# A change to a kernel

A Trainium2 kernel in Tile. Each change is traced through the code before it is run; then its result is given, and at the end why.

## The inputs

From the reference program:

~~~python
D_MODEL = 1024
BATCH = 1
SEQ = 256
DEPTH = 1
D_MIX = 512
N_BRANCH = 3
GLA_HEADS = 4
GLA_DK = 64
GLA_DV = 128
GLA_RANK = 16
GLA_TAU = 16.0
GLA_CHUNK = 64
POOL_WINDOWS = (2, 4, 8, 16)
POOL_GROUPS = 4
POOL_GC = D_MIX // POOL_GROUPS
MOBA_HEADS = 8
MOBA_DH = D_MIX // MOBA_HEADS
MOBA_BLOCK = 256
MOBA_TOPK = 3
MOBA_QBLOCK = 128
D_FF = -(-8 * D_MODEL // (3 * 256)) * 256
EPS = 1e-6
NEG = -1e30
IN_SIZES = (GLA_HEADS * GLA_DK, GLA_HEADS * GLA_DK, GLA_HEADS * GLA_DV, GLA_RANK,
            GLA_HEADS * GLA_DV, D_MIX, D_MIX, D_MIX, D_MIX, N_BRANCH * D_MODEL)
D_IN = sum(IN_SIZES)
CHUNK = 64
NEG_BIG = -1e30
HG_HEADS = 8
HG_DK = 128
HG_DV = 128
HG_QK = HG_HEADS * HG_DK
HG_W = HG_HEADS * HG_DV
ML_HEADS = 4
ML_DQK = 128
ML_DV = 256
ML_CONV = 4
ML_QK = ML_HEADS * ML_DQK
ML_W = ML_HEADS * ML_DV
MB_HEADS = 16
MB_P = 64
MB_GROUPS = 4
MB_N = 128
MB_CONV = 4
MB_W = MB_HEADS * MB_P
MB_CONV_DIM = MB_W + 2 * MB_GROUPS * MB_N
D_FF_2 = 2816
FFN_CONV = 3
def setup_inputs(seed=0):
    out = dict(first_inputs(seed))
    for name, value in second_inputs(seed + 1).items():
        if name != "x":
            out[name + "_2"] = value
    return out
def setup_inputs(seed=0):
    import zlib
    import numpy as np
    out = dict(_drawn_inputs(seed))
    spreads = {}
    factors = {'hg_norm_g_2': 7.161,
     'ml_conv_b_2': 8.0,
     'ml_norm_g_2': 7.109,
     'mb_conv_b_2': 6.664,
     'mb_d_2': 4.949,
     'mb_norm_g_2': 3.735,
     'ffn_conv_b_2': 6.475,
     'norm2_g_2': 5.228}
    for name, (base, spread) in spreads.items():
        noise = np.random.default_rng([zlib.crc32(name.encode()), seed]).standard_normal(out[name].shape)
        drawn = base * np.exp(spread * noise) if base else spread * noise
        out[name] = jnp.asarray(drawn.astype(out[name].dtype))
    for name, factor in factors.items():
        out[name] = (out[name] * factor).astype(out[name].dtype)
    return out
~~~

## The kernel

This version passes the check below. Parts that the changes do not touch are left out, as marked.

~~~python
from contextlib import ExitStack
import numpy as np
import concourse.bass as bass
import concourse.tile as tile
from concourse import mybir
F32 = mybir.dt.float32
F32R = mybir.dt.float32r
U32 = mybir.dt.uint32
I32 = mybir.dt.int32
AF = mybir.ActivationFunctionType
ALU = mybir.AluOpType
AX = mybir.AxisListType
T = 256
D = 1024
KT = 8
DFF = 2816
FT = DFF // 128
EPS = 1e-6
NEG = -1e30
LV = (1, 2, 4, 8, 16)
KB = {8: 6, 16: 8, 256: 3, 384: 4, 512: 3}
WBUF = dict(wr=2, wh=3, wl=3)
NBIG = 10
BW = 2112
PP = 4
MOBA_H = 8
NPOW = 1
CUTS = lambda n: (4, 4)
NFIRST = 3
N2 = 3
FIRSTCUT = {2: 4, 3: 2}
WARM = 42
AH0 = 4
FN = 0
MID = [("mv", 0), ("qk", 0), ("mv", 1), ("qk", 1), ("mv", 2), ("qk", 2), ("mv", 3), ("qk", 3), ("mo", 0), ("mo", 1), ("mo", 2), ("mo", 3), ("xbc", 0), ("xbc", 1), ("xbc", 2), ("xbc", 3), ("xbc", 4), ("z", 0), ("xbc", 5), ("z", 1), ("xbc", 6), ("z", 2), ("xbc", 7), ("z", 3)]
MID_ML = ("xbc", 0)
# ... lines 37 to 66 left out
CONST, CONST_OFF, ALIBI = _const_arrays()
def _vec_list(i):
    f = np.float32
    def ch(a):
        a = np.asarray(a).reshape(-1)
        return a.reshape(-1, 128).T
    def taps(a):
        a = np.asarray(a)
        a = a.reshape(a.shape[-2], -1, 128)
        return a.transpose(2, 1, 0).reshape(128, -1)
# ... lines 77 to 99 left out
VEC_W = dict(gla_b_g=2, gla_norm=1,
# ... lines 101 to 103 left out
VEC_OFF = {}
# ... lines 105 to 108 left out
VEC_N = _at
# ... lines 110 to 112 left out
PW = 2144
WW = 2176
PIECES = []
PIECE_AT = {}
def _add(key, mat, k0, nk, c0, nc):
    PIECE_AT[key] = len(PIECES)
    PIECES.append((mat, k0, nk, c0, nc))
def _plan():
    def src(blk, name):
        return ("w_in", IN1[name]) if blk == "1" else ("w_in_2", IN2[name])
    def cm(blk, name, js):
        mat, c0 = src(blk, name)
        for j in js:
            _add((blk + name, j), mat, 0, 8, c0 + 256 * j, 256)
    def tm(blk, name, js):
        mat, c0 = src(blk, name)
        for j in js:
            _add((blk + name, j), mat, 4 * (j % 2), 4, c0 + 512 * (j // 2), 512)
    def tail(blk, wo, fg, fu, up0, wd):
        for j in range(4):
            _add((blk + "wo", j), wo, 4 * (j % 2), 4, 512 * (j // 2), 512)
        for j in range(11):
            _add((blk + "fg", j), fg, 0, 8, 256 * j, 256)
            _add((blk + "fu", j), fu, 0, 8, up0 + 256 * j, 256)
        for j in range(2):
            for s in range(6):
                _add((blk + "wd", j, s), wd, 4 * s, min(4, FT - 4 * s), 512 * j, 512)
# ... lines 140 to 167 left out
BIG = {PIECE_AT[k] for b in "12" for k in ((b + "wo", 3), (b + "fg", 0), (b + "fu", 0))} | {PIECE_AT["2hi", 0]}
# ... lines 169 to 175 left out
    for n, (mat, k0, nk, c0, nc) in enumerate(PIECES):
# ... lines 177 to 195 left out
class Prog:
    def __init__(self, ctx, tc, A):
        self.tc, self.nc, self.A = tc, tc.nc, A
        e = ctx.enter_context
        self.cp = e(tc.tile_pool(name="cp", bufs=1))
        self.wp = e(tc.tile_pool(name="wp", bufs=3))
        e(tc.tile_pool(name="pd", bufs=1)).tile([128, 48], F32, name="padw")
        self.big = e(tc.tile_pool(name="big", bufs=NBIG))
        self.hp = e(tc.tile_pool(name="hp", bufs=1))
        self.wk = e(tc.tile_pool(name="wk", bufs=2))
        self.pp = e(tc.tile_pool(name="pp", bufs=PP, space=bass.MemoryType.PSUM))
        self.dp = e(tc.tile_pool(name="dp", bufs=1, space=bass.MemoryType.DRAM))
        self.mx = e(tc.tile_pool(name="mx", bufs=8 - PP, space=bass.MemoryType.PSUM))
# ... lines 209 to 214 left out
    def urgent(self, f, *a):
        with self.tc.high_priority():
            return f(*a)
    def name(self, s="t"):
        self.n += 1
        return f"{s}{self.n}"
    def b8(self, dt=F32, w=2048):
        return self.big.tile([128, BW], dt, tag="b8", name=self.name("b"))[:, :w]
    def w1(self, w=256):
        return self.wk.tile([128, w], F32, tag=f"k{w}", name=self.name("k"), bufs=KB[w])
    def hold(self):
        return self.wk.tile([128, 512], F32, tag="hold", name=self.name("hold"), bufs=2)
    def ps(self):
        return self.mx.tile([128, 512], F32, tag="mx", name=self.name("m"))
    def pps(self):
        return self.pp.tile([128, 512], F32, tag="pp", name=self.name("pp"))
    def v(self, name, j=0, n=1):
        o, w = VEC_OFF[name]
        return self.vec[:, o + j:o + j + n]
    def c(self, name):
        o, w = CONST_OFF[name]
        return self.const[:, o:o + w]
    def act(self, out, in_, func=AF.Copy, **k):
        return self.nc.scalar.activation(out=out, in_=in_, func=func, **k)
    def tt(self, out, a, b, op):
        return self.nc.vector.tensor_tensor(out=out, in0=a, in1=b, op=op)
    def stt(self, out, a, s, b, op0, op1):
        return self.nc.vector.scalar_tensor_tensor(out=out, in0=a, scalar=s, in1=b, op0=op0, op1=op1)
    def ts(self, out, a, s1, s2, op0, op1=None):
        if op1 is None:
            return self.nc.vector.tensor_scalar(out, a, s1, None, op0=op0)
        return self.nc.vector.tensor_scalar(out, a, s1, s2, op0=op0, op1=op1)
    def mm(self, out, lhsT, rhs, start=True, stop=True):
        return self.nc.tensor.matmul(out, lhsT=lhsT, rhs=rhs, start=start, stop=stop)
    def split(self, src, hi, lo, scale=None):
        self.act(hi, src, AF.Copy, scale=1.0 if scale is None else scale)
        if scale is None:
            self.tt(lo, src, hi.bitcast(F32), ALU.subtract)
        else:
            self.stt(lo, src, scale, hi.bitcast(F32), ALU.mult, ALU.subtract)
    def tick(self):
        for f in self.pend:
            f()
        self.pend = []
        for g in list(self.bg):
            if next(g, self) is self:
                self.bg.remove(g)
    def drain(self, gens=None):
        for g in list(self.bg) if gens is None else gens:
            for _ in g:
                pass
            if g in self.bg:
                self.bg.remove(g)
    def start(self, *gens):
        def run():
            for g in gens:
                yield from g
        g = run()
        self.bg.append(g)
        return g
    def setup(self):
        nc, A = self.nc, self.A
        self.x = self.cp.tile([128, 2, D], F32, name="x")
        self.const = self.cp.tile([128, CONST.shape[1]], F32, name="const")
        self.vec = self.cp.tile([128, VEC_N], F32, name="vecs")
        self.wg2 = self.cp.tile([16, 256], F32, name="wg2")
        self.mhalf = self.cp.tile([128, 16], F32, name="mhalf")
        self.warm = self.wk.tile([128, 1024], mybir.dt.bfloat16, tag="junk", name="warm", bufs=1)[:, :128]
        self.nc.vector.memset(self.warm, 0.0)
        self.nc.vector.memset(self.mhalf, -0.5)
        self.ones = self.cp.tile([128, 128], F32, name="ones")
        self.nc.vector.memset(self.ones, 1.0)
        self.sg = self.cp.tile([128, 16], F32, name="sgain")
        self.ident = self.c("ident")
        self.cp.tile([128, 16], F32, name="pad")
    def load_first(self):
        nc, A = self.nc, self.A
        xg = self.b8(w=KT + KT * T)
        self.pre, self.xt = xg[:, :KT], xg[:, KT:].rearrange("p (k t) -> p k t", k=KT)
        xt = self.xt
        xh, xl = self.r8()
        bufs = [self.buffers(0), self.buffers(1)]
        cols = [slice(512 * k, 512 * k + 512) for k in range(4)]
        def load_w(k, q):
            q.dma_start(out=bufs[k // 4][0][:, cols[k % 4]], in_=A["w"][k // 4, :, cols[k % 4]])
        for k in range(KT):
            s = slice(KT + T * k if k else 0, KT + T * k + T)
            nc.sync.dma_start(out=xg[:, s], in_=A["xt"][:, s])
            load_w(k, nc.sync if k > 1 else nc.scalar)
        self.act(self.sg[:, 12:13], self.mhalf[:, 0:1], AF.Square)
        ps = self.ps()
        for _ in range(WARM):
            self.mm(ps[:, :128], self.warm, self.warm)
        self.fetched = 2
        y = [self.pps() for _ in range(2)]
        for k in range(KT):
            raw, hi, lo = bufs[k // 4]
            c = cols[k % 4]
            g = self.pre[:, k:k + 1]
            if k:
                self.act(xh[:, k], xt[:, k], scale=g)
            else:
                self.ts(xh[:, k], xt[:, k], g, None, ALU.mult)
            self.act(hi[:, c], raw[:, c])
            self.stt(xl[:, k], xt[:, k], g, xh[:, k].bitcast(F32), ALU.mult, ALU.subtract)
            self.tt(lo[:, c], raw[:, c], hi[:, c].bitcast(F32), ALU.subtract)
            for i, (a, w) in enumerate(((xh, hi), (xl, hi), (xh, lo))):
                for t in range(2):
                    self.mm(y[t], a[:, k, 128 * t:128 * t + 128], w[:, c], start=k == 0 and i == 0,
                            stop=k == KT - 1 and i == 2)
        self.fetch(4)
        for t in range(2):
            nc.sync.dma_start(out=self.x[:, t], in_=A["x"][128 * t:128 * t + 128])
        nc.sync.dma_start(out=self.const, in_=A["const"])
        self.fetch(5)
        nc.sync.dma_start(out=self.vec, in_=A["vec"])
        nc.sync.dma_start(out=self.wg2, in_=A["wg2"])
        return xh, xl, y
    def load_consts(self):
        self.ts(self.sg[:, 0:1], self.v("gla_norm"), 0.5, None, ALU.mult)
        self.ts(self.sg[:, 1:2], self.v("hg_norm"), 0.5, None, ALU.mult)
        self.ts(self.sg[:, 2:4], self.v("ml_norm", 0, 2), 0.5, None, ALU.mult)
        self.ts(self.sg[:, 4:12], self.v("mb_norm", 0, 8), 0.25, None, ALU.mult)
    def load_gains(self, j, n):
        g = self.b8(w=n * D)
        self.nc.gpsimd.dma_start(out=g, in_=self.A["gains"][:, D * j:D * (j + n)].to_broadcast([128, n * D]))
        return [g[:, D * i:D * i + D] for i in range(n)]
    def buffers(self, n):
        raw = self.wp.tile([128, PW], F32, tag="wr", name=f"wr{n}", bufs=WBUF["wr"])
        if n in BIG:
            return raw, self.b8(F32R), self.b8(F32R)
        return (raw, *(self.wp.tile([128, WW], F32R, tag=g, name=f"{g}{n}", bufs=WBUF[g]) for g in ("wh", "wl")))
    def fetch(self, upto):
        while self.fetched < min(upto, len(PIECES)):
            n = self.fetched
            mat, k0, nk, c0, ncol = PIECES[n]
            w = nk * ncol
            raw, hi, lo = self.buffers(n)
            cut = lambda m: [(w * i // m, w * (i + 1) // m) for i in range(m)]
            for a, b in cut(FIRSTCUT.get(n, 1)):
                self.nc.sync.dma_start(out=raw[:, a:b], in_=self.A["w"][n, :, a:b])
            hc, lc = CUTS(n)
            for a, b in cut(hc):
                self.act(hi[:, a:b], raw[:, a:b])
            for a, b in cut(lc):
                self.tt(lo[:, a:b], raw[:, a:b], hi[:, a:b].bitcast(F32), ALU.subtract)
            self.split_w[n] = tuple(t[:, :w].rearrange("p (k c) -> p k c", k=nk) for t in (hi, lo))
            self.fetched += 1
    def piece(self, key, ahead=2):
        n = PIECE_AT[key]
        self.fetch(n + 1 + ahead)
        return self.split_w.pop(n)
    def three(self, out, pairs, start=True, stop=True, low=0):
        n = len(pairs)
        k = 0
        for i in (0, 1, 2) if low == 0 else (0, 2, 1):
            for (ah, al), (bh, bl) in pairs:
                a, b = ((ah, bh), (ah, bl), (al, bh))[i]
                self.mm(out, a, b, start=start and k == 0, stop=stop and k == 3 * n - 1)
                k += 1
    def mm_tm(self, out, X, t, w, k0=0, start=True, stop=True):
        s = slice(128 * t, 128 * t + 128)
        self.three(out, [((X[0][:, k0 + k, s], X[1][:, k0 + k, s]), (w[0][:, k], w[1][:, k]))
                         for k in range(w[0].shape[1])], start, stop, 1)
    def proj_cm(self, key, X, done):
        wh, wl = self.piece(key)
        nk, ncol = wh.shape[1], wh.shape[2]
        xh, xl = X
        for c0 in range(0, ncol // 128, 2):
            ps = self.pps().rearrange("p (c t) -> p c t", c=2)
            for c in range(2):
                s = slice(128 * (c0 + c), 128 * (c0 + c + 1))
                self.three(ps[:, c], [((wh[:, k, s], wl[:, k, s]), (xh[:, k], xl[:, k])) for k in range(nk)])
            done(ps, c0)
        self.tick()
    def proj_tm(self, name, j, X, done):
        if j % 2 == 0:
            self.open[name] = [self.pps() for _ in range(2)]
        w = self.piece((name, j))
        for t in range(2):
            self.mm_tm(self.open[name][t], X, t, w, 4 * (j % 2), j % 2 == 0, j % 2 == 1)
        if j % 2:
            done(self.open.pop(name), slice(256 * j - 256, 256 * j + 256))
        self.tick()
    def proj_tm_all(self, key, X, done):
        w = self.piece(key)
        n = w[0].shape[2]
        ps = [self.pps()[:, :n] for _ in range(2)]
        for t in range(2):
            self.mm_tm(ps[t], X, t, w)
        done(ps)
        self.tick()
    def rsq(self, src, mul, total=False):
        n = src.shape[1]
        if total:
            s = self.w1(16)
# ... lines 411 to 425 left out
    def square_sum(self, src, out):
        w = src.shape[1]
        junk = self.wk.tile([128, 512], F32, tag="junk", name=self.name("junk"), bufs=1)
        self.nc.scalar.activation(out=junk[:, :w], in_=src, func=AF.Square, accum_out=out)
    def to_km(self, src, gain, t, hi, lo, scale=None):
        n = src.shape[1] // 128
        one = gain.shape[1] == 1
        s = slice(128 * t, 128 * t + 128)
        parts = []
        for q in range(0, n, 4):
            part = src[:, 128 * q:128 * q + 512]
            if scale is not None:
                hn = self.w1(512)
                if q:
                    self.act(hn, part, scale=scale)
                else:
                    self.ts(hn, part, scale, None, ALU.mult)
                part = hn
            parts.append(part)
        def stage():
            banks = []
            for part in parts:
                ps = self.ps().rearrange("p (k t) -> p k t", k=4)
                for k in range(4):
                    self.nc.tensor.transpose(ps[:, k], part[:, 128 * k:128 * k + 128], self.ident)
                banks.append(ps)
            for b, ps in enumerate(banks):
                q = 4 * b
                if one:
                    self.split(ps, hi[:, q:q + 4, s], lo[:, q:q + 4, s], scale=gain)
                else:
                    for k in range(4):
                        self.split(ps[:, k], hi[:, q + k, s], lo[:, q + k, s], scale=gain[:, q + k:q + k + 1])
        return stage
    def mean_square(self, src, out):
        junk = self.wk.tile([128, 512], F32, tag="junk", name=self.name("junk"), bufs=1)
        self.nc.scalar.activation(out=junk[:, :src.shape[1]], in_=src, func=AF.Square, scale=D ** -0.5, accum_out=out)
    def power(self, a):
        r = self.w1(16)[:, :1]
        self.nc.gpsimd.tensor_tensor(out=r, in0=a, in1=self.mhalf[:, :1], op=ALU.pow)
        return r
    def x_rstd(self, t):
        ss = self.w1(8)
        for q in range(2):
            self.mean_square(self.x[:, t, 512 * q:512 * q + 512], ss[:, q:q + 1])
        self.ts(ss[:, 2:3], ss[:, 1:2], ss[:, 0:1], EPS, ALU.add, ALU.add)
        return self.power(ss[:, 2:3])
    def first_h(self, r, rb, h):
        yield
        ps = self.ps()
        for t in range(2):
            d = self.w1()
            self.ts(d[:, :128], self.ident, r[t], None, ALU.mult)
            self.mm(ps[:, 128 * t:128 * t + 128], self.ones, d[:, :128])
        self.act(rb, ps[:, :T])
        for k in range(0, KT, 2):
            x = self.xt[:, k:k + 2]
            self.tt(x, x, rb[:, None, :].to_broadcast([128, 2, T]), ALU.mult)
            for i in (k, k + 1):
                self.split(self.xt[:, i], h[0][:, i], h[1][:, i], scale=self.pre[:, i:i + 1])
            yield
    def post_norm(self, t, yg, a):
        r = self.power(a)
        for q in range(2):
            s = slice(512 * q, 512 * q + 512)
            self.stt(self.x[:, t, s], yg[:, s], r, self.x[:, t, s], ALU.mult, ALU.add)
    def pre_half(self, t, q, buf, gain, ss):
        s = slice(512 * q, 512 * q + 512)
        self.mean_square(self.x[:, t, s], ss[:, q:q + 1])
        self.tt(buf[:, s], self.x[:, t, s], gain[:, s], ALU.mult)
    def pre_norm(self, t, buf, ss, h):
        self.ts(ss[:, 2:3], ss[:, 1:2], ss[:, 0:1], EPS, ALU.add, ALU.add)
        r = self.power(ss[:, 2:3])
        self.ts(buf[:, 0:512], buf[:, 0:512], r, None, ALU.mult)
        self.act(buf[:, 512:1024], buf[:, 512:1024], scale=r)
        s = slice(128 * t, 128 * t + 128)
        def stage():
            for q in (0, 4):
                ps = self.ps().rearrange("p (k t) -> p k t", k=4)
                for k in range(4):
                    self.nc.tensor.transpose(ps[:, k], buf[:, 128 * (q + k):128 * (q + k) + 128], self.ident)
                self.split(ps, h[0][:, q:q + 4, s], h[1][:, q:q + 4, s])
        return stage
    def new_h(self):
        def one(nm):
            t = self.hp.tile([128, 2048], F32R, tag=nm, name=self.name(nm), bufs=1)
            return t.rearrange("p (k t) -> p k t", k=KT)
        return one("hhi"), one("hlo")
    def new_at(self, n):
        at = []
        for _ in range(n):
            a = self.b8()[:, :1536].rearrange("p (h c) -> p h c", h=4)
            self.nc.gpsimd.memset(a, 0.0)
            at.append(a)
        return at
    def r8(self, n=8):
        if n == 4:
            a = self.b8(F32R).rearrange("p (s k t) -> p s k t", s=2, k=4)
            return a[:, 0], a[:, 1]
        return tuple(self.b8(F32R).rearrange("p (k t) -> p k t", k=n) for _ in range(2))
    def decay_levels(self, order, where, per, Q, K, Fd, at, tots):
        nc = self.nc
        nh = len(order)
        lv = self.c("lvl").rearrange("p (l c) -> p l c", l=6)
        av = self.hold()[:, :64 * nh].rearrange("p (g c) -> p g c", c=32)
        fl = lambda a: a.rearrange("p c t -> p (c t)")
        def banks(n, width, body):
            for s0 in range(0, nh, n):
                pv = self.ps()[:, :2 * n * width].rearrange("p (g c) -> p g c", c=width)
                for i in range(n):
                    body(pv, i, *where(order[s0 + i]))
                yield s0, pv
        def small(q):
            def body(pv, i, p, c):
                for t in range(2):
                    for j in range(4):
                        s = slice(128 * t + 32 * j, 128 * t + 32 * j + 32)
                        self.mm(pv[32 * j:32 * j + 32, 2 * i + t], K[p, c, s], q[p, c, s])
            return banks(per, 32, body)
# ... lines 545 to 558 left out
                def body(pv, i, p, c):
                    for t in range(2):
                        for b in range(2):
                            s = 128 * t + 64 * b
                            self.mm(pv[64 * b:64 * b + 32, 2 * i + t], K[p, c, s:s + 32], Q[p, c, s + 32:s + 64])
# ... lines 564 to 567 left out
                def body(pv, i, p, c):
                    for t in range(2):
                        s = 128 * t
                        self.mm(pv[0:64, 2 * i + t], K[p, c, s:s + 64], Q[p, c, s + 64:s + 128])
# ... lines 572 to 575 left out
                def body(pv, i, p, c):
                    self.mm(wide(pv)[:, i], K[p, c, 0:128], Q[p, c, 128:256])
# ... lines 578 to 595 left out
    def place(self, at, s0, p0, np_, c0, src):
        k, n = src.shape[1] // 2, src.shape[2]
        d = at[s0 // 4][p0:p0 + np_, s0 % 4:s0 % 4 + k].rearrange("p h (b c) -> p h b c", b=3)
        self.act(d[:, :, 0:3:2, c0:c0 + n], src.rearrange("p (h b) c -> p h b c", b=2))
# ... lines 600 to 627 left out
    def silu2(self, out, src):
        w = 1
        for n in src.shape[1:]:
            w *= n
        th = self.w1(512 if w > 256 else 256)[:, :w]
        t3 = th if len(src.shape) == 2 else th.rearrange("p (a b) -> p a b", a=src.shape[1])
        self.act(t3, src, AF.Tanh, scale=0.5)
        self.stt(out, t3, 1.0, src, ALU.add, ALU.mult)
    def silu_tm(self, dst):
        def done(ps, c):
            for t in range(2):
                self.silu2(dst[:, t, c], ps[t])
        return done
# ... lines 641 to 670 left out
        def turn(c):
            turned[c] = []
            for s in prob.pop(c):
                tp = self.ps()
                for j in range(3):
                    nc.tensor.transpose(tp[:, 128 * j:128 * j + 128], s[:, 128 * j:128 * j + 128], self.ident)
                pt = self.w1(384)
                self.act(pt, tp[:, :384])
                turned[c].append(pt)
        def values(c):
            pts = turned.pop(c)
            po = self.ps()
            for t, o, ts in ((0, slice(0, 256), slice(0, 256)), (1, slice(128, 256), slice(256, 384))):
                for i, p in enumerate(rows):
                    h = 2 * c + i
                    self.mm(po[p, o], v[:, t, 64 * h:64 * h + 64], pts[i][:, ts], start=t == 0, stop=t == 1)
            self.split(po[:, :T], OH[:, c], OL[:, c])
# ... lines 688 to 702 left out
        src, lag = u, 1
# ... lines 704 to 724 left out
        ps = self.ps()
# ... lines 726 to 736 left out
    def gates(self, b, gkey, h):
        G = self.b8().rearrange("p (k t) -> p k t", k=8)
        for j in range(4):
            self.proj_cm((gkey, 4 * b + j), h,
                         lambda ps, c0, j=j: self.act(G[:, 2 * j:2 * j + 2], ps, AF.Tanh, scale=0.5))
        return G
    def branch(self, G, nm, Y, mixed=None):
        first = self.mix is None
        if first:
            self.mix = self.b8().rearrange("p (k t) -> p k t", k=8)
        per = 4 if Y[0].shape[1] == 4 else 2
        def done(ps, c0, j):
            n = per * j + c0
            acc = self.mix[:, n:n + 2]
            if first:
                self.stt(acc, G[:, n:n + 2], 1.0, ps, ALU.add, ALU.mult)
            else:
                t3 = self.w1(512).rearrange("p (a b) -> p a b", a=2)
                self.stt(t3, G[:, n:n + 2], 1.0, ps, ALU.add, ALU.mult)
                self.tt(acc, acc, t3, ALU.add)
            if mixed:
                self.split(acc, mixed[0][:, n:n + 2], mixed[1][:, n:n + 2], scale=0.5)
        for j in range(8 // per):
            self.proj_cm((nm, j), Y, lambda ps, c0, j=j: done(ps, c0, j))
    def out_tiles(self, key, M, half, chain):
        w, y = {}, {}
        def go(j, t):
            q, last = j // 2, j % 2 == 1
            if j not in w:
                w[j] = self.piece((key, j), ahead=AH0 if j == 0 else 0)
            if not last:
                y[t, q] = self.pps()
            self.mm_tm(y[t, q], M, t, w[j], 4 * last, not last, last)
            if last:
                half(t, q, y[t, q])
        for j in range(4):
            go(j, 0)
        stage = self.urgent(chain, 0)
        self.fetch(self.fetched + FN)
        for j in range(4):
            if j == 3:
                stage()
            go(j, 1)
        return lambda: self.urgent(chain, 1)
    def down_tiles(self, key, f, half, chain):
        for j in range(2):
            w, stage = {}, None
            y = [self.pps() for _ in range(2)]
            todo = [(s, t) for s in range(6 if j == 0 else 3) for t in range(2)]
            if j:
                todo += [(s, t) for t in range(2) for s in range(3, 6)]
            for s, t in todo:
                if stage and s == 5:
                    stage()
                k0 = 4 * s
                if s not in w:
                    w[s] = self.piece((key, j, s), ahead=2 if j == 0 or s < 3 else 5 - s)
                nk = w[s][0].shape[1]
                self.three(y[t], [((f[k0 + k][0][:, 128 * t:128 * t + 128], f[k0 + k][1][:, 128 * t:128 * t + 128]),
                                   (w[s][0][:, k], w[s][1][:, k])) for k in range(nk)], s == 0, s == 5, 1)
                if s == 5:
                    half(t, j, y[t])
                    if j and t == 0:
                        stage = self.urgent(chain, 0)
                        self.fetch(self.fetched + 1)
        return lambda: self.urgent(chain, 1)
    def first_tm(self, keys, h, psum, done, rest):
        w = {}
        for t in range(2):
            for i, k in enumerate(keys):
                if t == 0:
                    w[k] = self.piece(k, ahead=0)
                ps, k0 = psum(k, t)
                self.mm_tm(ps, h, t, w[k], k0, k0 == 0, k0 + w[k][0].shape[1] == KT)
                for f in self.pend:
                    f()
                s = done(k, t, ps)
                self.pend = [s] if s else []
                if t == 0 and i == 0:
                    stage = rest()
            if t == 0:
                stage()
    def turn(self, store, k, t, ps):
        s = self.w1()
        self.act(s, ps)
        def stage():
            if t == 0:
                store[k] = self.ps().rearrange("p (c t) -> p c t", c=2)
            for c in range(2):
                self.nc.tensor.transpose(store[k][:, c, 128 * t:128 * t + 128], s[:, 128 * c:128 * c + 128],
                                         self.ident)
        return stage
    def ffn(self, blk, h, gate, up, rest):
        f, st, got = [], {}, {}
        keys = [(blk + "fg", 0), (blk + "fu", 0), (blk + "fg", 1), (blk + "fu", 1)][:NFIRST]
        ps = {}
        def psum(k, t):
            if t == 0:
                ps[k] = self.pps()
            return ps[k][:, T * t:T * t + T], 0
        self.first_tm(keys, h, psum, lambda k, t, ps: self.turn(st, k, t, ps), rest)
        def pair(j):
            t = self.w1(512)
            self.tt(t.rearrange("p (a b) -> p a b", a=2), got.pop(("fg", j)), got.pop(("fu", j)), ALU.mult)
            if len(f) % 8 == 0:
                self.fcur = (self.b8(F32R), self.b8(F32R))
            o = 256 * (len(f) % 8)
            hi, lo = self.fcur[0][:, o:o + 512], self.fcur[1][:, o:o + 512]
            self.split(t, hi, lo)
            for c in range(2):
                f.append((hi[:, 256 * c:256 * c + 256], lo[:, 256 * c:256 * c + 256]))
        def late():
            for n, k in enumerate(keys):
                kind, j = k[0][1:], k[1]
                got[kind, j] = (gate, up)[n % 2](st[k], j)
                if n % 2:
                    pair(j)
# ... lines 854 to 858 left out
                def done(ps, c0):
                    self.tick()
                    got[kind, j] = ev(ps, j)
# ... lines 862 to 865 left out
    def block1(self, xg):
# ... lines 867 to 871 left out
        r = [self.cp.tile([128, 1], F32, name=f"r0_{t}") for t in range(2)]
        def ev_v(dst):
            def done(ps, c):
                for t in range(2):
                    self.act(dst[:, t, c], ps[t], scale=r[t])
            return done
# ... lines 878 to 886 left out
        def ev_mq(ps, j):
            for c in range(2):
                self.stt(mq[:, 2 * j + c], ps[:, c], self.const[:, o + 2 * j + c:o + 2 * j + c + 1], rb, ALU.mult, ALU.mult)
# ... lines 890 to 905 left out
        gt = self.wk.tile([128, 2, 16], F32, tag="g1", name="g1", bufs=1)
        def ev_gr(ps, j):
            for t in range(2):
                if j:
                    self.act(gt[:, t], ps[t][:, 248:264])
                    self.silu2(gr[:, t, 264:512], ps[t][:, :248])
                else:
                    self.silu2(gr[:, t, 0:264], ps[t])
        self.proj_tm_all(("1gr", 1), h, lambda ps: ev_gr(ps, 1))
        gd = self.start(self.gla_decay(gt, Fd))
        self.proj_tm_all(("1gr", 0), h, lambda ps: ev_gr(ps, 0))
        self.proj_cm(("1gq", 0), h, lambda ps, c0: self.act(GQ, ps, scale=0.125))
        self.proj_cm(("1gk", 0), h, lambda ps, c0: self.act(GK, ps))
        self.drain([gd])
        wh = lambda hh: (slice(64 * (hh % 2), 64 * (hh % 2) + 64), hh // 2)
        order = (0, 2, 1, 3)
        gla = self.start(
# ... lines 923 to 927 left out
        G = self.gates(2, "1gt", h)
# ... lines 929 to 932 left out
        G = self.gates(1, "1gt", h)
        self.drain([pool])
        self.branch(G, "1brb", yb)
        G = self.gates(0, "1gt", h)
# ... lines 937 to 939 left out
        post, pre = self.load_gains(0, 2)
        h = self.new_h()
        buf = self.b8().rearrange("p (t c) -> p t c", t=2)
        ss = [[self.w1(8) for _ in range(2)] for _ in range(2)]
        def half(t, q, y):
            s = slice(512 * q, 512 * q + 512)
            self.mean_square(y, ss[t][0][:, q:q + 1])
            self.tt(buf[:, t, s], y, post[:, s], ALU.mult)
        def chain(t):
            a = ss[t][0]
            self.ts(a[:, 2:3], a[:, 1:2], a[:, 0:1], EPS, ALU.add, ALU.add)
            self.post_norm(t, buf[:, t], a[:, 2:3])
            for q in range(2):
                self.pre_half(t, q, buf[:, t], pre, ss[t][1])
            return self.pre_norm(t, buf[:, t], ss[t][1], h)
        def gate(ps, j):
            s3 = self.w1(512).rearrange("p (a b) -> p a b", a=2)
            self.act(s3, ps, AF.Silu)
            return s3
        rest = self.out_tiles("1wo", mixed, half, chain)
        f = self.ffn("1", h, gate, lambda ps, j: ps, rest)
        post1, pre1 = self.load_gains(2, 2)
        h = self.new_h()
        buf1 = self.b8().rearrange("p (t c) -> p t c", t=2)
        ss1 = [[self.w1(8) for _ in range(2)] for _ in range(2)]
        def half1(t, q, y):
            s = slice(512 * q, 512 * q + 512)
            self.mean_square(y, ss1[t][0][:, q:q + 1])
            self.tt(buf1[:, t, s], y, post1[:, s], ALU.mult)
        def chain(t):
            a = ss1[t][0]
            self.ts(a[:, 2:3], a[:, 1:2], a[:, 0:1], EPS, ALU.add, ALU.add)
            self.post_norm(t, buf1[:, t], a[:, 2:3])
            for q in range(2):
                self.pre_half(t, q, buf1[:, t], pre1, ss1[t][1])
            return self.pre_norm(t, buf1[:, t], ss1[t][1], h)
        return h, self.down_tiles("1wd", f, half1, chain)
    def conv(self, out, ps, wname, bname, ch, taps):
        w = lambda k: self.v(wname, taps * ch + k)
        self.act(out, ps, AF.Identity, scale=w(taps - 1), bias=self.v(bname, ch))
        for d in range(1, taps):
            self.stt(out[:, d:], ps[:, :T - d], w(taps - 1 - d), out[:, d:], ALU.mult, ALU.add)
    def conv_silu(self, out, ps, wname, bname, ch0, taps):
        u3 = self.w1(512).rearrange("p (a b) -> p a b", a=2)
        for c in range(2):
            self.conv(u3[:, c], ps[:, c], wname, bname, ch0 + c, taps)
        self.silu2(out, u3)
    def lb_consts(self):
        lbt = self.wk.tile([128, 6, 8], F32, tag="lb", name="lbt", bufs=1)
# ... lines 989 to 999 left out
    def rows(self, rt):
        nc = self.nc
        ps = self.ps()[:, :T]
# ... lines 1003 to 1006 left out
        self.act(x, ps, AF.Identity, bias=self.v("rows", 0))
# ... lines 1008 to 1010 left out
        R = self.wk.tile([128, T], F32, tag="rowR", name="rowR", bufs=1)
        nc.vector.memset(R, 0.0)
        one = self.ones[0:16, 0:1].to_broadcast([16, T])
        row = lambda n: self.wk.tile([n, T], F32, tag="rowt", name=self.name("rowt"), bufs=3)
# ... lines 1015 to 1025 left out
        al = self.wk.tile([16, 2], F32, tag="rowa", name="rowa", bufs=1)
# ... lines 1027 to 1036 left out
        cols = self.wk.tile([128, 2, 128], F32, tag="rowc", name="rowc", bufs=1)
# ... lines 1038 to 1041 left out
        em = self.wk.tile([128, 8], F32, tag="rowe", name="rowe", bufs=1)
# ... lines 1043 to 1045 left out
    def store_rows(self, name, src):
        d = self.dp.tile([src.shape[0], T + 128], F32, name=name)
        self.nc.gpsimd.dma_start(out=d[:, 0:T], in_=src)
        self.nc.gpsimd.dma_start(out=d[:, T:], in_=src[:, 128:T])
        return d
    def row_bc(self, d, j):
        w = self.w1(384)
        self.nc.gpsimd.dma_start(out=w, in_=d[j:j + 1, :].to_broadcast([128, T + 128]))
        return w
    def causal_w(self, w, col):
        msk = self.c("cmask")
        for i, (a, b) in enumerate(((0, 256), (256, 384))):
            self.stt(w[:, a:b], w[:, a:b], self.rcols[:, i, col:col + 1], msk[:, a:b], ALU.add, ALU.min)
        self.act(w, w, AF.Exp)
        return w
    def mlstm(self, q, k, v, SO, Y):
        nc = self.nc
        dn = self.wk.tile([128, 5, 8], F32, tag="mdn", name="mdn", bufs=1)
        prob = {}
        bc = {h: self.row_bc(self.row_ml, h) for h in range(2)}
        def scores(h):
            w = self.causal_w(bc.pop(h), h)
            st = self.ps()
            self.mm(st[:, 0:256], k[:, h, 0:128], q[:, h, 0:256])
            self.mm(st[:, 256:384], k[:, h, 128:256], q[:, h, 128:256])
            self.stt(w, st[:, :384], 0.25 * 128 ** -0.5, w, ALU.mult, ALU.mult)
            prob[h] = w
# ... lines 1073 to 1111 left out
    def ssd(self, xs, Bm, Cm, SZ, Y):
# ... lines 1113 to 1128 left out
        ss = self.wk.tile([128, 8], F32, tag="sss", name="sss", bufs=1)
        cb, ms, py = {}, {}, {}
        def weights(h):
            g = h // 4
            if h % 4 == 0:
                cb[g] = self.ps()
                self.mm(cb[g][:, 0:256], Bm[:, g, 0:128], Cm[:, g, 0:256])
                self.mm(cb[g][:, 256:384], Bm[:, g, 128:256], Cm[:, g, 128:256])
            w = self.causal_w(bc.pop(h), 64 + h)
            self.stt(w, w, 0.25, cb[g][:, :384], ALU.mult, ALU.mult)
            ms[h] = w
# ... lines 1140 to 1175 left out
    def block2(self, h, rest):
# ... lines 1177 to 1179 left out
        self.ml_gain = self.cp.tile([128, 8], F32, name="mlg")
        self.ts(self.ml_gain.rearrange("p (h e) -> p h e", e=2), self.v("ml_norm", 0, 2)[:, None, :].to_broadcast([128, 4, 2]),
                0.5, None, ALU.mult)
        V = tm(self.b8())
        keys = [("2hi", j) for j in range(N2)]
        V_ps = {}
        def psum(k, t):
            j = k[1]
            if j % 2 == 0:
                V_ps[j // 2, t] = self.pps()
            return V_ps[j // 2, t], 4 * (j % 2)
        def ev_i(k, t, ps):
            if k[1] % 2:
                self.act(V[:, t, 256 * k[1] - 256:256 * k[1] + 256], ps)
# ... lines 1194 to 1198 left out
        def ev_f(ps, c0, j):
            th = self.w1(512)
            self.act(th.rearrange("p (a b) -> p a b", a=2), ps, AF.Tanh, scale=0.5)
            for c in range(2):
                n = 2 * j + c
                lb = lambda i: self.lb[:, i, n:n + 1]
                a = th[:, T * c:T * c + T]
                self.ts(Fd[:, n], a, lb(1), lb(2), ALU.mult, ALU.add)
                self.ts(K[:, n], a, lb(4), lb(3), ALU.mult, ALU.add)
# ... lines 1208 to 1211 left out
        SG = tm(self.b8())
# ... lines 1213 to 1218 left out
        rt = self.wk.tile([128, 2, 128], F32, tag="rowc", name="rowg", bufs=1)
        self.nc.gpsimd.memset(rt, 0.0)
        def ev_hg(ps, j):
            for t in range(2):
                if j:
                    for o, c, n in ((0, 244, 4), (32, 248, 4), (64, 252, 16)):
                        self.act(rt[:, t, o:o + n], ps[t][:, c:c + n])
                    self.silu2(SG[:, t, 780:1024], ps[t][:, :244])
                else:
                    self.silu2(SG[:, t, 512:780], ps[t])
# ... lines 1229 to 1231 left out
        MV = self.b8(w=2056).rearrange("p (t h c) -> p t h c", t=2, h=4)
        self.nc.gpsimd.memset(MV[:, :, :, 256:257], 1.0)
        SO = tm(self.b8())
        qk = eight(self.b8())
        xs, bcm, SZ, mlstm = [], [], [], None
# ... lines 1237 to 1261 left out
        xs, bcm, SZ = xs[0], bcm[0], SZ[0]
# ... lines 1263 to 1265 left out
        G = self.gates(0, "2gt", h)
        self.branch(G, "2brh", yh)
        G = self.gates(1, "2gt", h)
        self.branch(G, "2brm", ym)
        G = self.gates(2, "2gt", h)
# ... lines 1271 to 1274 left out
        h = self.new_h()
        buf = self.b8().rearrange("p (t c) -> p t c", t=2)
        ss = [self.w1(8) for _ in range(2)]
        def half(t, q, y):
            xs = self.x[:, t, 512 * q:512 * q + 512]
            self.tt(xs, xs, y, ALU.add)
            self.pre_half(t, q, buf[:, t], pre, ss[t])
        rest = self.out_tiles("2wo", mixed, half, lambda t: self.pre_norm(t, buf[:, t], ss[t], h))
        def ev(ps, n0):
            s3 = self.w1(512).rearrange("p (a b) -> p a b", a=2)
            for c in range(2):
                self.conv(s3[:, c], ps[:, c], "ffn_conv_w", "ffn_conv_b", n0 + c, 3)
            return s3
        def gate(ps, j):
            s3 = ev(ps, 2 * j)
            self.act(s3, s3, AF.Silu)
            return s3
        f = self.ffn("2", h, gate, lambda ps, j: ev(ps, FT + 2 * j), rest)
        return f
    def final(self, f, out):
        g, = self.load_gains(5, 1)
        buf = self.b8().rearrange("p (t c) -> p t c", t=2)
        ss = [self.w1(8) for _ in range(2)]
        def half(t, q, ps):
            s = slice(512 * q, 512 * q + 512)
            xs = self.x[:, t, s]
            self.tt(xs, xs, ps, ALU.add)
            self.pre_half(t, q, buf[:, t], g, ss[t])
        def chain(t):
            a, s = ss[t], slice(128 * t, 128 * t + 128)
            self.ts(a[:, 2:3], a[:, 1:2], a[:, 0:1], EPS, ALU.add, ALU.add)
            r = self.power(a[:, 2:3])
            self.ts(buf[:, t, 0:512], buf[:, t, 0:512], r, None, ALU.mult)
            self.act(buf[:, t, 512:1024], buf[:, t, 512:1024], scale=r)
            self.nc.sync.dma_start(out=out[s, 0:512], in_=buf[:, t, 0:512])
            self.nc.scalar.dma_start(out=out[s, 512:1024], in_=buf[:, t, 512:1024])
            return lambda: None
        self.down_tiles("2wd", f, half, chain)()
    def run(self, out):
        self.setup()
        xg = self.load_first()
        h, rest = self.block1(xg)
        f = self.block2(h, rest)
        self.final(f, out)
def kernel(**inputs):
    import concourse.bacc as bacc
    from concourse.bass_utils import run_bass_kernel_spmd
    arrays = pack(inputs)
    nc = bacc.Bacc("TRN2", target_bir_lowering=False, num_devices=1)
    aps = {k: nc.dram_tensor(k, a.shape, mybir.dt.from_np(a.dtype), kind="ExternalInput").ap()
           for k, a in arrays.items()}
    out = nc.dram_tensor("out", (T, D), F32, kind="ExternalOutput").ap()
    with tile.TileContext(nc) as tc, ExitStack() as ctx:
        Prog(ctx, tc, aps).run(out)
    r = run_bass_kernel_spmd(nc, [arrays], core_ids=[0])
    return r.results[0]["out"].reshape(1, T, D)
~~~

## The check

Each version is built for the chip and then run in the instruction-level simulator with its race detector on. The run must end, and the outputs must be finite and agree with the reference within bounds. A version can fail by a data race, a semaphore race, a deadlock, NaN or inf, wrong values, a read of memory that it has not written, or a refusal by the build. The simulator fills memory that was never written with NaN and refuses most reads of bytes that still belong to an earlier tile. Tile gives a tile its slot at its first write; tiles of one tag take their slots in the order in which the code first writes them, while other ready work may be reordered; a deadlock over slots is found when the kernel is built. The race detector takes semaphore waits and drains, with what follows from them, as order. Queue order serves between TensorE's matmuls and transposes, except in the row-tile case below; on another engine it does not order a compute instruction's write after an earlier compute instruction's read, whatever the distance. It also counts as data races, when nothing orders them, two engines on one PSUM bank and 32-partition quadrant, reads included; two matmuls from different row tiles of one tiling mode into one bank and quadrant; and two Pool instructions in which different Q7 cores both read or both write the same 16 partitions, the cores being counted from each operand's start partition. A wait on an engine's compute instruction covers its earlier compute instructions. Most reads of SBUF or PSUM bytes last written under another tensor's name are refused, padding included.

## Change 1, to the kernel above

~~~diff
--- before.py
+++ after.py
@@ -364,18 +364,20 @@
         n = PIECE_AT[key]
         self.fetch(n + 1 + ahead)
         return self.split_w.pop(n)
-    def three(self, out, pairs, start=True, stop=True, low=0):
+    def three(self, out, pairs, start=True, stop=True, low=0, between=None):
         n = len(pairs)
         k = 0
-        for i in (0, 1, 2) if low == 0 else (0, 2, 1):
+        for n3, i in enumerate((0, 1, 2) if low == 0 else (0, 2, 1)):
+            if n3 == 2 and between:
+                between()
             for (ah, al), (bh, bl) in pairs:
                 a, b = ((ah, bh), (ah, bl), (al, bh))[i]
                 self.mm(out, a, b, start=start and k == 0, stop=stop and k == 3 * n - 1)
                 k += 1
-    def mm_tm(self, out, X, t, w, k0=0, start=True, stop=True):
+    def mm_tm(self, out, X, t, w, k0=0, start=True, stop=True, between=None):
         s = slice(128 * t, 128 * t + 128)
         self.three(out, [((X[0][:, k0 + k, s], X[1][:, k0 + k, s]), (w[0][:, k], w[1][:, k]))
-                         for k in range(w[0].shape[1])], start, stop, 1)
+                         for k in range(w[0].shape[1])], start, stop, 1, between)
     def proj_cm(self, key, X, done):
         wh, wl = self.piece(key)
         nk, ncol = wh.shape[1], wh.shape[2]
@@ -460,16 +462,19 @@
     def mean_square(self, src, out):
         junk = self.wk.tile([128, 512], F32, tag="junk", name=self.name("junk"), bufs=1)
         self.nc.scalar.activation(out=junk[:, :src.shape[1]], in_=src, func=AF.Square, scale=D ** -0.5, accum_out=out)
-    def power(self, a):
+    def part(self, src, ss, q):
+        self.mean_square(src, ss[:, q:q + 1])
+        if q == 0:
+            self.ts(ss[:, 2:3], ss[:, 0:1], EPS, None, ALU.add)
+    def power(self, ss, last=1):
         r = self.w1(16)[:, :1]
-        self.nc.gpsimd.tensor_tensor(out=r, in0=a, in1=self.mhalf[:, :1], op=ALU.pow)
+        self.nc.gpsimd.scalar_tensor_tensor(out=r, in0=ss[:, last:last + 1], scalar=ss[:, 2:3], in1=self.mhalf[:, :1], op0=ALU.add, op1=ALU.pow)
         return r
     def x_rstd(self, t):
         ss = self.w1(8)
         for q in range(2):
-            self.mean_square(self.x[:, t, 512 * q:512 * q + 512], ss[:, q:q + 1])
-        self.ts(ss[:, 2:3], ss[:, 1:2], ss[:, 0:1], EPS, ALU.add, ALU.add)
-        return self.power(ss[:, 2:3])
+            self.part(self.x[:, t, 512 * q:512 * q + 512], ss, q)
+        return self.power(ss)
     def first_h(self, r, rb, h):
         yield
         ps = self.ps()
@@ -484,18 +489,17 @@
             for i in (k, k + 1):
                 self.split(self.xt[:, i], h[0][:, i], h[1][:, i], scale=self.pre[:, i:i + 1])
             yield
-    def post_norm(self, t, yg, a):
-        r = self.power(a)
+    def post_norm(self, t, yg, ss):
+        r = self.power(ss)
         for q in range(2):
             s = slice(512 * q, 512 * q + 512)
             self.stt(self.x[:, t, s], yg[:, s], r, self.x[:, t, s], ALU.mult, ALU.add)
     def pre_half(self, t, q, buf, gain, ss):
         s = slice(512 * q, 512 * q + 512)
-        self.mean_square(self.x[:, t, s], ss[:, q:q + 1])
+        self.part(self.x[:, t, s], ss, q)
         self.tt(buf[:, s], self.x[:, t, s], gain[:, s], ALU.mult)
     def pre_norm(self, t, buf, ss, h):
-        self.ts(ss[:, 2:3], ss[:, 1:2], ss[:, 0:1], EPS, ALU.add, ALU.add)
-        r = self.power(ss[:, 2:3])
+        r = self.power(ss)
         self.ts(buf[:, 0:512], buf[:, 0:512], r, None, ALU.mult)
         self.act(buf[:, 512:1024], buf[:, 512:1024], scale=r)
         s = slice(128 * t, 128 * t + 128)
@@ -778,22 +782,35 @@
                 stage()
             go(j, 1)
         return lambda: self.urgent(chain, 1)
-    def down_tiles(self, key, f, half, chain):
+    def down_tiles(self, key, f, half, chain, narrow=False):
         for j in range(2):
             w, stage = {}, None
             y = [self.pps() for _ in range(2)]
             todo = [(s, t) for s in range(6 if j == 0 else 3) for t in range(2)]
             if j:
                 todo += [(s, t) for t in range(2) for s in range(3, 6)]
+            def go(s, t, ks, cs=slice(0, 512)):
+                x = lambda k, i: f[4 * s + k][i][:, 128 * t:128 * t + 128]
+                self.three(y[t][:, cs], [((x(k, 0), x(k, 1)), (w[s][0][:, k, cs], w[s][1][:, k, cs])) for k in ks],
+                           s == 0, s == 5 and ks[-1] == 1, 1)
             for s, t in todo:
-                if stage and s == 5:
-                    stage()
-                k0 = 4 * s
                 if s not in w:
                     w[s] = self.piece((key, j, s), ahead=2 if j == 0 or s < 3 else 5 - s)
-                nk = w[s][0].shape[1]
-                self.three(y[t], [((f[k0 + k][0][:, 128 * t:128 * t + 128], f[k0 + k][1][:, 128 * t:128 * t + 128]),
-                                   (w[s][0][:, k], w[s][1][:, k])) for k in range(nk)], s == 0, s == 5, 1)
+                ks = range(w[s][0].shape[1])
+                if narrow and j and t and s >= 3:
+                    if s == 5:
+                        for c in (0, 256):
+                            cs = slice(c, c + 256)
+                            for i in range(3, 6):
+                                go(i, t, range(w[i][0].shape[1]), cs)
+                            half(t, j, y[t][:, cs], c)
+                    continue
+                if stage and s == 5:
+                    go(s, t, ks[:1])
+                    stage()
+                    go(s, t, ks[1:])
+                else:
+                    go(s, t, ks)
                 if s == 5:
                     half(t, j, y[t])
                     if j and t == 0:
@@ -807,15 +824,14 @@
                 if t == 0:
                     w[k] = self.piece(k, ahead=0)
                 ps, k0 = psum(k, t)
-                self.mm_tm(ps, h, t, w[k], k0, k0 == 0, k0 + w[k][0].shape[1] == KT)
+                self.mm_tm(ps, h, t, w[k], k0, k0 == 0, k0 + w[k][0].shape[1] == KT,
+                           stage if t == 0 and i == len(keys) - 1 else None)
                 for f in self.pend:
                     f()
                 s = done(k, t, ps)
                 self.pend = [s] if s else []
                 if t == 0 and i == 0:
                     stage = rest()
-            if t == 0:
-                stage()
     def turn(self, store, k, t, ps):
         s = self.w1()
         self.act(s, ps)
@@ -943,12 +959,10 @@
         ss = [[self.w1(8) for _ in range(2)] for _ in range(2)]
         def half(t, q, y):
             s = slice(512 * q, 512 * q + 512)
-            self.mean_square(y, ss[t][0][:, q:q + 1])
+            self.part(y, ss[t][0], q)
             self.tt(buf[:, t, s], y, post[:, s], ALU.mult)
         def chain(t):
-            a = ss[t][0]
-            self.ts(a[:, 2:3], a[:, 1:2], a[:, 0:1], EPS, ALU.add, ALU.add)
-            self.post_norm(t, buf[:, t], a[:, 2:3])
+            self.post_norm(t, buf[:, t], ss[t][0])
             for q in range(2):
                 self.pre_half(t, q, buf[:, t], pre, ss[t][1])
             return self.pre_norm(t, buf[:, t], ss[t][1], h)
@@ -964,12 +978,10 @@
         ss1 = [[self.w1(8) for _ in range(2)] for _ in range(2)]
         def half1(t, q, y):
             s = slice(512 * q, 512 * q + 512)
-            self.mean_square(y, ss1[t][0][:, q:q + 1])
+            self.part(y, ss1[t][0], q)
             self.tt(buf1[:, t, s], y, post1[:, s], ALU.mult)
         def chain(t):
-            a = ss1[t][0]
-            self.ts(a[:, 2:3], a[:, 1:2], a[:, 0:1], EPS, ALU.add, ALU.add)
-            self.post_norm(t, buf1[:, t], a[:, 2:3])
+            self.post_norm(t, buf1[:, t], ss1[t][0])
             for q in range(2):
                 self.pre_half(t, q, buf1[:, t], pre1, ss1[t][1])
             return self.pre_norm(t, buf1[:, t], ss1[t][1], h)
@@ -1295,21 +1307,24 @@
         g, = self.load_gains(5, 1)
         buf = self.b8().rearrange("p (t c) -> p t c", t=2)
         ss = [self.w1(8) for _ in range(2)]
-        def half(t, q, ps):
-            s = slice(512 * q, 512 * q + 512)
+        def half(t, q, ps, c=0):
+            a, w = ss[t], ps.shape[1]
+            s = slice(512 * q + c, 512 * q + c + w)
             xs = self.x[:, t, s]
             self.tt(xs, xs, ps, ALU.add)
-            self.pre_half(t, q, buf[:, t], g, ss[t])
+            self.part(xs, a, 3 if c else q)
+            if w < 512 and not c:
+                self.tt(a[:, 2:3], a[:, 2:3], a[:, 1:2], ALU.add)
+            self.tt(buf[:, t, s], xs, g[:, s], ALU.mult)
         def chain(t):
-            a, s = ss[t], slice(128 * t, 128 * t + 128)
-            self.ts(a[:, 2:3], a[:, 1:2], a[:, 0:1], EPS, ALU.add, ALU.add)
-            r = self.power(a[:, 2:3])
-            self.ts(buf[:, t, 0:512], buf[:, t, 0:512], r, None, ALU.mult)
-            self.act(buf[:, t, 512:1024], buf[:, t, 512:1024], scale=r)
-            self.nc.sync.dma_start(out=out[s, 0:512], in_=buf[:, t, 0:512])
-            self.nc.scalar.dma_start(out=out[s, 512:1024], in_=buf[:, t, 512:1024])
+            s, m = slice(128 * t, 128 * t + 128), 608
+            r = self.power(ss[t], 3 if t else 1)
+            self.act(buf[:, t, m:], buf[:, t, m:], scale=r)
+            self.ts(buf[:, t, :m], buf[:, t, :m], r, None, ALU.mult)
+            self.nc.sync.dma_start(out=out[s, :m], in_=buf[:, t, :m])
+            self.nc.scalar.dma_start(out=out[s, m:], in_=buf[:, t, m:])
             return lambda: None
-        self.down_tiles("2wd", f, half, chain)()
+        self.down_tiles("2wd", f, half, chain, True)()
     def run(self, out):
         self.setup()
         xg = self.load_first()
~~~

### Trace

**Step 1. Hunks in order.**
- `three` and `mm_tm` gain `between`, called when `n3 == 2`, before the third product pass.
- `part` is new. It writes `ss[:, q]` and, for q = 0, `ss[:, 2:3]`. `power` takes `ss` and `last`, and issues a Pool `scalar_tensor_tensor`.
- `x_rstd`, `post_norm`, `pre_half` and `pre_norm` move to these helpers.
- `down_tiles` gains `narrow` and an inner `go`. It cuts s = 5 around `stage()` and, when narrow, splits the last tile into two 256-column halves of one `pp` bank.
- `first_tm` passes `stage` as `between` for the last key at t = 0, instead of calling it after the loop.
- block1's `half`, `half1` and both `chain`s use `part` and the new `post_norm`.
- `final`: `half` takes a column offset `c`, uses `ss` column 3, and the output split moves to m = 608.

**Step 2. `three`.** With low = 1 the order is (0, 2, 1). `n` stays the pair count and `n3` counts passes. k runs to 3n-1, so start lands on the first matmul and stop on the last, as before. `between` fires after 2n matmuls and writes other banks only (`self.ps()` in `mx`, while `out` is in `pp`). The Trainium skill's PSUM page says `first_mm` clears bits over its own 2 KiB bank, so the transposes do not touch the open sum's bits.

**Step 3. Does `power` read only written columns?** `ss` is `w1(8)`, 8 wide. For q = 0, `mean_square` writes column 0 and `self.ts(ss[:, 2:3], ss[:, 0:1], EPS, None, ALU.add)` writes column 2. For q = 1 column 1 is written. Then `in0=ss[:, last:last + 1]` with last = 1 plus `scalar=ss[:, 2:3]` gives s1 + s0 + EPS, raised to -0.5 from `mhalf`. That is the old value. Every caller writes q = 0 and q = 1 first: `x_rstd` loops over both; block1's `half` comes at j = 1 and j = 3 of `out_tiles`, and `half1` at s = 5 of j = 0 and j = 1 of `down_tiles`; `pre_half` is called for both q before `pre_norm`.

**Step 4. Is the Pool instruction legal?** All operands are SBUF, [128, 1], fp32 and start at partition 0, so no PSUM reaches GpSimd. The pow on Pool already ran as `tensor_tensor`. Whether the builder accepts `scalar_tensor_tensor` on this engine is not settled by a printed line, and the Trainium skill does not say. Each Q7 core reads and writes its own 16 partitions, and all operands start at the same partition, so the cores line up. The neighbouring ScalarE and VectorE producers and consumers are ordered by generated semaphores.

**Step 5. Other callers of `power`.** `rsq` is partly left out. Its header takes a multi-column `src`, while `power` was fixed to one column, and `mhalf` is 16 wide. Whether `rsq` calls `power` is unseen, and no guess is made. Every printed call is updated: `x_rstd`, `post_norm`, `pre_norm` and `final`.

**Step 6. `first_tm`, can `stage` be unbound or wait on itself?** Keys number 3 (NFIRST = 3, N2 = 3). At t = 0, i = 0 the conditional is false, so `stage` is not evaluated; `stage = rest()` follows. At i = 2 it is bound and passed. It transposes `buf` for t = 1 and writes `h[..., 128:256]`. The t = 0 matmuls read columns 0 to 127 and the t = 1 matmuls come later, so every h read follows its write in code order. The chain behind `stage` depends on PSUM sums finished before `first_tm`, not on the group it interrupts.

Slots of `mx` (4) in `ffn`: before, first writes went k0, k1, q0, q4, k2. Now they go k0, q0, q4, k1, k2. At k2 the tiles k0 and k1 stay live until `late`, while q0 and q4 are released by their `split`s, which need only ScalarE and VectorE. No cycle appears. The pending `turn` stage of key 1 now runs after the transposes and needs the fourth slot, which is free once any earlier `mx` tile is done.

**Step 7. `down_tiles`, not narrow ("1wd").** FT = 22, so s = 5 has min(4, 22-20) = 2 k-tiles. `ks` is range(2). j = 0: `stage` is None, so `go(5, t, range(2))` has ks[-1] = 1 and stop is true; for s = 0, start is true. j = 1, t = 0, s = 5: `stage` is still None, then `half`, then `stage` is set. j = 1, t = 1, s = 5: `go(ks[:1])` has ks[-1] = 0, stop false; the transposes run; `go(ks[1:])` has ks[-1] = 1, stop true, start false. Both k-tiles are covered once. Moving `self.piece` before `stage()` changes nothing there, since w[5] was taken at t = 0.

**Step 8. Narrow ("2wd"), j = 1.** First trips: s = 0..2 for both t over columns 0 to 511, start at s = 0, setting the bits for all columns. t = 0 runs s = 3, 4, 5 in full, then `half(0, 1, y[0])` and `chain(0)`. t = 1: s = 3 and s = 4 hit `continue`; w[3], w[4], w[5] are already in `w`. At s = 5, c = 0: i = 3 (k 0..3), i = 4 (0..3), i = 5 (0..1) into columns 0 to 255, start false, stop at i = 5. Then c = 256 likewise. Every column gets 22 k-tiles once. No start recurs, so the bits on columns 256 to 511 stay set and the second half adds. After this `continue` skips the full `half`, so no double add into `x`.

The three pieces are held for t = 1 as in the old order; wh and wl have 3 slots and these are the final pieces, so nothing waits for a slot behind them.

**Step 9. Same bank read while written?** `self.tt(xs, xs, ps, ALU.add)` reads columns 0 to 255 while the matmuls for columns 256 to 511 target the same bank and quadrants. Without order this would be a collision. The accesses are on one tile, and Tile's bank-overlap tracking orders any same-bank pair of two engines within a tensor: the second half's matmuls wait for that read. `part` and the gain multiply read `x`, not PSUM, so that single read is the whole exposure. The stop on the first half precedes its read.

**Step 10. `final` sums.** t = 0: w = 512; q = 0 writes a0 and a2 = a0 + EPS; q = 1 writes a1; `power(ss[0], 1)` is right. t = 1: q = 0 gives a2. c = 0 with w = 256 writes a1, then `w < 512 and not c` adds it to a2. c = 256 writes a3 through `3 if c else q`; `part` with q = 3 leaves a2 alone. `power(ss[1], 3)` = a3 + a2, all 1024 columns. Slices are 512:768 and 768:1024.

**Step 11. Output.** `buf[:, t, 608:]` is 416 wide on ScalarE, and `:608` is on VectorE; the two DMAs cover 0..607 and 608..1023 from matching bytes. Each producing engine writes its range before its DMA, and all 1024 columns of `buf` were written by the gain multiplies.

**Step 12. Weighing.** No printed line yields a fault. The riskiest access is the half-bank read in step 9, closed by same-tensor bank ordering; next are the column-3 sum, closed by `3 if t else 1`, and the Pool instruction, left open only in builder acceptance. A pass is expected.

Verdict before the run: it passes the check (chance of passing: 86 in 100).

### Result

The version was refused by the build.

~~~text
ValueError: I-303: Engine Pool is invalid for TensorScalarPtr instruction. Must be DVE. A scalar_tensor_tensor runs only on the Vector engine (DVE), and the compiler refuses the program. Use nc.vector.scalar_tensor_tensor
  line 1331, in run: h, rest = self.block1(xg)
  line 896, in block1: self.ts(r[t], self.x_rstd(t), 1.0, None, ALU.mult)
  line 477, in x_rstd: return self.power(ss)
  line 471, in power: self.nc.gpsimd.scalar_tensor_tensor(out=r, in0=ss[:, last:last + 1], scalar=ss[:, 2:3], in1=self.mhalf[:, :1], op0=ALU.add, op1=ALU.pow)
~~~

## Trying a fix

The message refuses TensorScalarPtr on engine Pool: a scalar_tensor_tensor may run only on DVE. The change put that instruction into `power`, at the message's line 471, to add `ss[:, last:last + 1]` and `ss[:, 2:3]` and raise the sum to -0.5 at once. `x_rstd` calls it first (477), from block1 (896) and `run` (1331). Step 4 left this acceptance open. The repair has to supply the same sum and power in a form that the build takes. Two `tensor_tensor` instructions do so: the power already ran on Pool in that form. Column 1 of the 16-wide tile takes the sum and column 0 the result, so `ss` stays unchanged. Mending `power` serves every printed caller, and no other printed line issues this instruction on Pool.

~~~diff
--- before.py
+++ after.py
@@ -468,6 +468,8 @@
             self.ts(ss[:, 2:3], ss[:, 0:1], EPS, None, ALU.add)
     def power(self, ss, last=1):
-        r = self.w1(16)[:, :1]
-        self.nc.gpsimd.scalar_tensor_tensor(out=r, in0=ss[:, last:last + 1], scalar=ss[:, 2:3], in1=self.mhalf[:, :1], op0=ALU.add, op1=ALU.pow)
+        w = self.w1(16)
+        r = w[:, :1]
+        self.nc.gpsimd.tensor_tensor(out=w[:, 1:2], in0=ss[:, last:last + 1], in1=ss[:, 2:3], op=ALU.add)
+        self.nc.gpsimd.tensor_tensor(out=r, in0=w[:, 1:2], in1=self.mhalf[:, :1], op=ALU.pow)
         return r
     def x_rstd(self, t):
~~~

Both instructions are plain `tensor_tensor` on SBUF, so the refused form is gone. The power reads column 1 only after the addition writes it, an order that Tile supplies. All operands start at partition 0, and `w1(16)` is still taken once per call, so slots do not change. What remains is the part the build had not reached: the half-bank read in the last tile, the moved transposes, and a possible call of `power` from the left-out part of `rsq`. None shows a printed fault. Chance of passing: 86 in 100.

The patched version stopped with an error in the simulator.

~~~text
RuntimeError: I-12141: start=False matmul into pp694_11944 outside an open accumulation group in that PSUM bank (none started, already stopped, or the data belongs to another group): missing start=True?
~~~

### A second try, on top of the first

The first try cured its fault: the build now ends, and a second fault that the refusal hid shows in the simulator. The message refuses a `start=False` matmul into a `pp` tile with no open group. For t = 1 of the narrow j = 1, the s = 0 trip opens one group over columns 0 to 511. The c = 0 pass ends at i = 5 with `ks[-1] == 1`, so `stop` closes it. The c = 256 pass then begins at i = 3 without a start. Step 8 asked only after the bits. Each half can get its own start and stop. Two starts in one bank would clear each other's bits, so each half gets its own `pp` tile from s = 0. Moving the stop to the second half would leave the first one read inside an open group.

~~~diff
--- before.py
+++ after.py
@@ -788,12 +788,15 @@
         for j in range(2):
             w, stage = {}, None
-            y = [self.pps() for _ in range(2)]
+            y = [{0: self.pps()}]
+            y.append({c: self.pps()[:, :256] for c in (0, 256)} if narrow and j else {0: self.pps()})
             todo = [(s, t) for s in range(6 if j == 0 else 3) for t in range(2)]
             if j:
                 todo += [(s, t) for t in range(2) for s in range(3, 6)]
-            def go(s, t, ks, cs=slice(0, 512)):
+            def go(s, t, ks, only=None):
                 x = lambda k, i: f[4 * s + k][i][:, 128 * t:128 * t + 128]
-                self.three(y[t][:, cs], [((x(k, 0), x(k, 1)), (w[s][0][:, k, cs], w[s][1][:, k, cs])) for k in ks],
-                           s == 0, s == 5 and ks[-1] == 1, 1)
+                for c in (list(y[t]) if only is None else [only]):
+                    cs = slice(c, c + y[t][c].shape[1])
+                    self.three(y[t][c], [((x(k, 0), x(k, 1)), (w[s][0][:, k, cs], w[s][1][:, k, cs])) for k in ks],
+                               s == 0, s == 5 and ks[-1] == 1, 1)
             for s, t in todo:
                 if s not in w:
@@ -803,8 +806,7 @@
                     if s == 5:
                         for c in (0, 256):
-                            cs = slice(c, c + 256)
                             for i in range(3, 6):
-                                go(i, t, range(w[i][0].shape[1]), cs)
-                            half(t, j, y[t][:, cs], c)
+                                go(i, t, range(w[i][0].shape[1]), c)
+                            half(t, j, y[t][c], c)
                     continue
                 if stage and s == 5:
@@ -815,5 +817,5 @@
                     go(s, t, ks)
                 if s == 5:
-                    half(t, j, y[t])
+                    half(t, j, y[t][0])
                     if j and t == 0:
                         stage = self.urgent(chain, 0)
~~~

Each 256-column half now starts at s = 0 and stops at s = 5 in its own bank, so no matmul without a start follows a stop, and the half-bank read no longer shares a bank with matmuls. The new risk is slots: narrow j = 1 writes three `pp` tiles of four. The third waits at most for a tile of j = 0, whose reader in `half` comes earlier in the code. The sums keep their 22 k-tiles, so a pass is likely unless another fault was hidden. Chance of passing: 88 in 100.

The patched version passed the check.

The run confirms that both patches together cure the faults for the check; it was not run on a chip. Given up are the single Pool instruction and, for t = 1 of the last j, one more `pp` tile and twice the matmuls at s = 0..2. In the first forecast, "None shows a printed fault" is false: `go` printed the early stop. In the second cause, "Step 8 asked only after the bits" is false: it also counted k-tiles and recorded both stops. "Two starts in one bank would clear each other's bits" is too broad: only the later start clears the bits of the earlier sum, and that does harm only while the earlier sum still has matmuls to come, as it would here after s = 0. `proj_cm` gives the two halves of one bank a start and a stop each, one sum after the other.

## Why change 1 failed

The deciding rule of the refusal comes from the build's message: the instruction kind and the engine decide it. Shapes, dtype and memory play no part: the operands are [128, 1] fp32 columns in SBUF.

Before the change the work was split. `self.ts(ss[:, 2:3], ss[:, 1:2], ss[:, 0:1], EPS, ALU.add, ALU.add)` summed on VectorE, and Pool ran only `tensor_tensor` with `ALU.pow`, which the build accepts.

The second rule comes from the simulator: as its message puts it for this kernel's matmuls, one without a start needs an accumulation group that is still open in its bank. Here, with both halves on the same partitions of one bank, a stop on half the columns ends it for the other half too. On trn2 the Trainium skill's PSUM page gives `last_mm` no observable effect: the bits stay set, as step 8 says, and the second half would still add. Before the change, each sum of `down_tiles` had its bank to itself and was stopped once, at s = 5, on its last matmul.

On a chip. The build refuses this version, so no program exists and nothing reaches a chip.

The trace in hindsight. Step 4 went wrong. It checked memory, dtype, start partition and core mapping, then noted that pow "already ran as `tensor_tensor`" and left engine acceptance as "not settled by a printed line". Step 12 still forecast a pass at 86. An accepted `tensor_tensor` says nothing about another instruction kind. The printed code gave a warning: the helper `stt` issues `self.nc.vector.scalar_tensor_tensor`, and the printed Pool compute calls were only `memset` and `tensor_tensor`, so the new line was the first of its kind on Pool in the printed code. The exact refusal rule stands only in the message.

Step 8 missed the second fault. It wrote down the stop at i = 5 and then "c = 256 likewise", and followed the bits but not the group that the first stop had closed. Its reading of the bits holds. Step 12's "No printed line yields a fault" is false for the same reason: the changed `go` and its two column passes are printed. Its claim that the half-bank read was the riskiest access also looked past that stop.

Step 6's order k0, q0, q4, k1, k2 holds by the printed code. Step 9's order over the half-bank read was not what failed; the patched version reads each half from its own `pp` tile and no longer rests on it.

To carry over. When a change fuses a step into a different instruction on GpSimd, check that this instruction kind is allowed on that engine, apart from the ALU op and operand memory. When it splits a PSUM sum by columns, follow the open group as well as the bits: for matmuls like this kernel's, the simulator lets no part add without a start after another part's stop in that bank. Parts with their own start and stop can share a bank one after the other; parts whose matmuls interleave can be given banks of their own, as here.
